# A change to a kernel

A Trainium2 kernel in Tile. Each change is traced through the code before it is run; then its result is given, and at the end why.

## The inputs

From the reference program:

~~~python
D_MODEL = 1024
BATCH = 1
SEQ = 2048
DEPTH = 1
A_HEADS = 8
A_HEAD_DIM = 64
A_WIDTH = A_HEADS * A_HEAD_DIM
DILATED_PATTERNS = ((128, 1), (512, 4), (2048, 16))
BLOCK = 128
B_HEADS = 8
B_NOPE_DIM = 64
B_ROPE_DIM = 32
B_V_DIM = 64
B_WIDTH = B_HEADS * B_V_DIM
Q_LORA_RANK = 256
KV_LORA_RANK = 128
ROPE_THETA = 10000.0
MIX_WIDTH = A_WIDTH + B_WIDTH
IN_SPLITS = (A_WIDTH, A_WIDTH, A_WIDTH, A_WIDTH, Q_LORA_RANK, KV_LORA_RANK, B_ROPE_DIM, B_WIDTH)
IN_WIDTH = A_WIDTH * 4 + Q_LORA_RANK + KV_LORA_RANK + B_ROPE_DIM + B_WIDTH
LN_EPS = 1e-5
RMS_EPS = 1e-6
DEEPNORM_ALPHA = (2 * DEPTH) ** 0.25
DEEPNORM_BETA = (8 * DEPTH) ** -0.25
kernel_name = "hybrid_dilated_mla_deepnorm"
_drawn_inputs = setup_inputs
def setup_inputs(seed: int = 0) -> dict:
    key = jax.random.key(seed)
    ks = jax.random.split(key, 9)
    f32 = jnp.float32
    x = jax.random.normal(ks[0], (BATCH, SEQ, D_MODEL), f32)
    w_in = jax.random.normal(ks[1], (D_MODEL, IN_WIDTH), f32) * D_MODEL ** -0.5
    q_norm_g = 1.0 + 0.02 * jax.random.normal(ks[2], (Q_LORA_RANK,), f32)
    w_uq = jax.random.normal(ks[3], (Q_LORA_RANK, B_HEADS * (B_NOPE_DIM + B_ROPE_DIM)), f32) * Q_LORA_RANK ** -0.5
    kv_norm_g = 1.0 + 0.02 * jax.random.normal(ks[4], (KV_LORA_RANK,), f32)
    w_ukv = jax.random.normal(ks[5], (KV_LORA_RANK, B_HEADS * (B_NOPE_DIM + B_V_DIM)), f32) * KV_LORA_RANK ** -0.5
    w_o = jax.random.normal(ks[6], (MIX_WIDTH, D_MODEL), f32) * (MIX_WIDTH ** -0.5) * DEEPNORM_BETA
    ln_g = 1.0 + 0.02 * jax.random.normal(ks[7], (D_MODEL,), f32)
    ln_b = 0.02 * jax.random.normal(ks[8], (D_MODEL,), f32)
    return {"x": x, "w_in": w_in, "q_norm_g": q_norm_g, "w_uq": w_uq, "kv_norm_g": kv_norm_g,
            "w_ukv": w_ukv, "w_o": w_o, "ln_g": ln_g, "ln_b": ln_b}
def setup_inputs(seed=0):
    import zlib
    import numpy as np
    out = dict(_drawn_inputs(seed))
    spreads = {}
    factors = {'q_norm_g': 8.0, 'w_uq': 2.702, 'kv_norm_g': 8.0, 'ln_g': 2.862, 'ln_b': 2.991}
    for name, (base, spread) in spreads.items():
        noise = np.random.default_rng([zlib.crc32(name.encode()), seed]).standard_normal(out[name].shape)
        drawn = base * np.exp(spread * noise) if base else spread * noise
        out[name] = __import__('jax').numpy.asarray(drawn.astype(out[name].dtype))
    for name, factor in factors.items():
        out[name] = (out[name] * factor).astype(out[name].dtype)
    return out
~~~

## The kernel

This version passes the check below. Parts that the changes do not touch are left out, as marked.

~~~python
from collections import deque
from contextlib import ExitStack
import numpy as np
import concourse.bass as bass
import concourse.tile as tile
from concourse import mybir
F32 = mybir.dt.float32
F32R = mybir.dt.float32r
BF16 = mybir.dt.bfloat16
AF = mybir.ActivationFunctionType
ALU = mybir.AluOpType
AX = mybir.AxisListType
PSUM = bass.MemoryType.PSUM
DRAM = bass.MemoryType.DRAM
P = 128
S = 2048
D = 1024
KT = D // P
NC = 4
CH = S // NC
NB = S // P
HEADS = 8
PAIRS = HEADS // 2
NEG = -1.0e30
LN_EPS = 1e-5
RMS_EPS = 1e-6
HOLD = 10
UQE = 20
SCB = 4
GFIRST = 4
GPAUSE = 6
LEAD = 33
TS = 0.36
T2 = 0.4
G2 = 1
OB = 2
LEAD4 = 98
ALPHA = 2.0 ** 0.25
SCALE_B = 96.0 ** -0.5
INV_FREQ = [
    "0x1.0000000000000p+0", "0x1.1feb340000000p-1", "0x1.43d1360000000p-2", "0x1.6c310e0000000p-3",
    "0x1.99999a0000000p-4", "0x1.ccab860000000p-5", "0x1.030dc40000000p-5", "0x1.235a720000000p-6",
    "0x1.47ae140000000p-7", "0x1.7089380000000p-8", "0x1.9e7c6e0000000p-9", "0x1.d22a500000000p-10",
    "0x1.0624de0000000p-10", "0x1.26d42c0000000p-11", "0x1.4b96be0000000p-12", "0x1.74eea60000000p-13",
]
MT = {"cq": (0, 1), "ckv": (2,), "ak": (3, 4, 5, 6), "aq": (7, 8, 9, 10), "ag": (11, 12, 13, 14), "bg": (15, 16, 17, 18)}
NMT = 19
DBG = None
def f32(ap):
    return ap.bitcast(F32)
def dma(eng, out, in_):
    out, in_ = (f32(t) if t.dtype == F32R else t for t in (out, in_))
    eng.dma_start(out=out, in_=in_)
def strip(ap):
    return ap.rearrange("p (r i) -> p i r", r=16)
def flat(ap):
    return ap
def nat(ap):
    return ap.rearrange("p (i r) -> p i r", r=16)
def n1(t, n, m=1):
    return t[:, n * P : (n + m) * P]
def n2(t, c, v, m=1):
    return t[:, c * CH : (c + m) * CH].rearrange("p (j v) -> p v j", v=4)[:, v]
def n3(t, r):
    return t.rearrange("p (j r) -> p r j", r=16)[:, r]
def s1(t, n, m=1):
    c, b = n // 4, n % 4
    return t[:, c * CH : (c + 1) * CH].rearrange("p (r b i) -> p b r i", r=16, b=4)[:, b : b + m]
def s2(t, c, v, m=1):
    return t.rearrange("p (c u v i) -> p v c u i", c=4, u=4, v=4)[:, v, c : c + m]
def s3(t, r):
    return t.rearrange("p (c r i) -> p r c i", c=4, r=16)[:, r]
class Order:
    def __init__(self, tc):
        self.tc = tc
        self.prev = None
        self.side = deque()
        self.every = 1.0
        self.debt = 0.0
    def _pin(self, ins):
        if self.prev is not None:
            self.tc.add_manual_dep(
                ins.ins, self.prev.name,
                mybir.DependencyInfo(mybir.DependencyClass.NoSync, mybir.DependencyReason.DATA), reason="order")
        self.prev = ins.ins
    def matmul(self, out, lhsT, rhs, start, stop):
        self._pin(self.tc.nc.tensor.matmul(out, lhsT, rhs, start=start, stop=stop))
    def transpose(self, out, in_, ident):
        self._pin(self.tc.nc.tensor.transpose(out, in_, ident))
    def plan(self, work, span):
        self.flush()
        self.side = deque(work)
        self.every = span / max(1, len(work))
        self.debt = 0.0
    def tick(self, units=1.0):
        self.debt += units
        while self.side and self.debt >= self.every:
            self.debt -= self.every
            self.side.popleft()()
    def flush(self):
        while self.side:
            self.side.popleft()()
class InOrder:
    def __init__(self, tc, engine):
        self.tc, self.engine, self.prev = tc, engine, None
    def __getattr__(self, name):
        def call(*args, **kwargs):
            ins = getattr(self.engine, name)(*args, **kwargs)
            if self.prev is not None:
                self.tc.add_manual_dep(
                    ins.ins, self.prev.name,
                    mybir.DependencyInfo(mybir.DependencyClass.NoSync, mybir.DependencyReason.DATA), reason="order")
            self.prev = ins.ins
            return ins
        return call
def body(ctx, tc, a, out):
    nc = tc.nc
    pe, act = Order(tc), InOrder(tc, nc.scalar)
    dram = ctx.enter_context(tc.tile_pool(name="dram", bufs=1, space=DRAM))
    def scratch(name, shape):
        return dram.tile(shape, F32, name=name)
# ... lines 122 to 133 left out
    mixd = scratch("mixd", [D, S])
    mdr = scratch("mdr", [PAIRS, 3, 2, S])
    nmd = scratch("nmd", [PAIRS, 2, S])
    sums = scratch("sums", [2 * PAIRS * NC, 2, CH])
    const = ctx.enter_context(tc.tile_pool(name="const", bufs=1))
    ident = const.tile([P, P], F32, name="ident")
    dma(nc.scalar, out=ident, in_=a["ident"])
    identb = const.tile([P, P], BF16, name="identb")
    nc.vector.tensor_copy(identb, ident)
    ones = const.tile([P, 64], F32, name="ones")
    nc.vector.memset(ones, 1.0)
    msk = const.tile([P, 3, 512], BF16, name="msk")
    mxb = const.tile([P, 512], BF16, name="mxb")
    bigp = ctx.enter_context(tc.tile_pool(name="bigp", bufs=1))
    def big(shape, dt, name):
        return bigp.tile(shape, dt, tag="big", name=name, bufs=16)
    def three(o, lh, ll, rh, rl, n):
        seq = [(lh, rh), (ll, rh), (lh, rl)]
        for k in range(n):
            for s, (l, r) in enumerate(seq):
                pe.matmul(o, l(k), r(k), start=(k == 0 and s == 0), stop=(k == n - 1 and s == 2))
                yield
    def run(gen):
        for _ in gen:
            pe.tick()
    def drain(gen):
        for _ in gen:
            pass
# ... lines 162 to 164 left out
        def rows(h):
            return slice((2 * p + h) * 64, (2 * p + h) * 64 + 64)
        def kx(h):
            t = d["KX", h] = big([P, S], F32R, "KX")
            dma(sync, out=t[0:64, :], in_=akh[rows(h), :])
            dma(sync, out=t[64:128, :], in_=akl[rows(h), :])
        def qx(h):
            t = d["QX", h] = big([P, S], F32R, "QX")
            dma(sync, out=t[0:64, :], in_=aql[rows(h), :])
            dma(sync, out=t[64:128, :], in_=aqh[rows(h), :])
        def ky(h):
            t = d["KY", h] = big([67, S], F32R, "KY")
            dma(sync, out=t[0:64, :], in_=akh[rows(h), :])
            dma(sync, out=t[64:67, :], in_=ali[2 * p + h, 0:3, :])
        def qy(h):
            t = d["QY", h] = big([67, S], F32R, "QY")
            dma(sync, out=t[0:64, :], in_=aqh[rows(h), :])
            dma(sync, out=t[64:66, :], in_=ali[2 * p + h, 3:5, :])
            dma(sync, out=t[66:67, :], in_=nmd[p, h : h + 1, :])
        def vb():
            t = d["vb"] = big([P, NB, P], F32, "vb")
            for c in range(4):
                dma(sync, out=t[:, 4 * c : 4 * c + 4, :],
                    in_=av.rearrange("(c j v) d -> c j v d", c=4, v=4)[c, :, :, cols])
        def vc():
            t = d["vc"] = big([P, NB, P], F32, "vc")
            dma(sync, out=t, in_=av.rearrange("(j r) d -> j r d", r=16)[:, :, cols])
        def va():
            t = d["va"] = room()
            dma(sync, out=t, in_=av.rearrange("(n p) d -> p n d", p=P)[:, :, cols])
        return d, [lambda h=h, f=f: f(h) for h in range(2) for f in (kx, qx, ky, qy)] + [vb, vc, va]
    with ExitStack() as p1:
        wp = p1.enter_context(tc.tile_pool(name="wp", bufs=2))
        ps = p1.enter_context(tc.tile_pool(name="ps", bufs=1, space=PSUM))
        xt = [[[big([P, 4, CH], F32R, f"x{w}{c}{g}") for g in range(2)] for w in "hl"] for c in range(NC)]
        def xh(c, k):
            return xt[c][0][k // 4][:, k % 4, :]
        def xl(c, k):
            return xt[c][1][k // 4][:, k % 4, :]
        def mm():
            return ps.tile([P, CH], F32, tag="mm", name="mm", bufs=6)
        def load_w(j, pool=None, tags=("wh", "wl"), parts=1):
            pool = pool or wp
            h = pool.tile([P, KT, P], F32R, tag=tags[0], name="wh")
            l = pool.tile([P, KT, P], F32R, tag=tags[1], name="wl")
            n = KT // parts
            for i in range(parts):
                ks = slice(i * n, (i + 1) * n)
                t = wp.tile([P, KT, P], F32, tag="ws", name="ws")
                dma(nc.sync, out=t[:, ks], in_=a["wi"][j][:, ks])
                nc.scalar.copy(h[:, ks], t[:, ks])
                nc.gpsimd.tensor_sub(l[:, ks], t[:, ks], f32(h[:, ks]))
            return h, l
        def m_tile(w, c):
            o = mm()
            run(three(o, lambda k: w[0][:, k, :], lambda k: w[1][:, k, :],
                      lambda k: xh(c, k), lambda k: xl(c, k), KT))
            return o
        def spill(st, o, hi_d, lo_d, rows, cols, scale=1.0):
            h = st.tile([P, CH], F32R, tag="hi", name="hi")
            l = st.tile([P, CH], F32R, tag="lo", name="lo")
            act.mul(h, o, scale)
            nc.vector.scalar_tensor_tensor(out=l, in0=o, scalar=scale, in1=f32(h), op0=ALU.mult, op1=ALU.subtract)
            dma(nc.sync, out=hi_d[rows, cols], in_=h)
            dma(nc.sync, out=lo_d[rows, cols], in_=l)
        def spill_times(st, o, r, hi_d, lo_d, rows, cols):
            t = st.tile([P, CH], F32, tag="sc", name="sc", bufs=SCB)
            nc.vector.tensor_mul(t, o, r)
            spill(st, t, hi_d, lo_d, rows, cols)
        def spill_q(st, o, rows, cols):
            h = st.tile([P, CH], F32R, tag="hi", name="hi")
            l = st.tile([P, CH], F32R, tag="lo", name="lo")
            hs = st.tile([P, CH], F32R, tag="sc", name="hs", bufs=SCB)
            nc.scalar.copy(h, o)
            nc.vector.tensor_sub(strip(l), nat(o), nat(f32(h)))
            nc.gpsimd.tensor_copy(strip(hs), nat(f32(h)))
            dma(nc.sync, out=aqn[rows, cols], in_=h)
            dma(nc.sync, out=aqh[rows, cols], in_=hs)
            dma(nc.sync, out=aql[rows, cols], in_=l)
        def keys(st, i, w):
            for c in range(NC):
                spill(st, m_tile(w, c), akh, akl, slice(i * P, (i + 1) * P), slice(c * CH, (c + 1) * CH))
        with ExitStack() as p1a:
            sm = p1a.enter_context(tc.tile_pool(name="sm", bufs=1))
            st = p1a.enter_context(tc.tile_pool(name="sta", bufs=2))
            def load_x(c):
                st = {}
                def load(k):
                    st[k] = sm.tile([P, 2, CH], F32, tag="xs", name="xs", bufs=2)
                    dma(nc.sync, out=st[k], in_=a["xs"][c][:, k : k + 2, :])
                def split(k, i):
                    t = st[k][:, i, :]
                    act.copy(xh(c, k + i), t)
                    eng = nc.vector if c == 0 or k + i == 7 else nc.gpsimd
                    eng.tensor_sub(xl(c, k + i), t, f32(xh(c, k + i)))
                loads = [lambda k=k: load(k) for k in range(0, KT, 2)]
                return loads, [lambda k=k, i=i: split(k, i) for k in range(0, KT, 2) for i in range(2)]
# ... lines 262 to 268 left out
            gain = sm.tile([P, 3], F32, name="gain")
            dma(act, out=gain, in_=a["gain"])
            onq = sm.tile([P, 1], F32, name="onq")
            nc.vector.memset(onq, 1.0)
            late = deque()
            for c in range(NC):
# ... lines 275 to 278 left out
                for j in range(3):
                    o = m_tile(w3[j], c)
                    q = sm.tile([P, CH], F32, tag="sq", name="sq", bufs=2)
# ... lines 282 to 285 left out
                    if j != 1:
                        v = ps.tile([1, CH], F32, tag="nm", name="nm", bufs=2)
                    def square_sum(j=j, cols=cols, v=v, q=q):
                        pe.matmul(v, onq, q, start=(j != 1), stop=(j != 0))
                        if j:
                            t = sm.tile([1, CH], F32, tag="ssq", name="ssq")
                            act.copy(t, v)
                            dma(nc.sync, out=ssq[j - 1 : j, cols], in_=t)
# ... lines 294 to 297 left out
        krp = krs_.enter_context(tc.tile_pool(name="krp", bufs=1))
        kr = krp.tile([P, NB, 32], F32, name="kr")
        rkv = krp.tile([P, NB], F32, name="rkv")
        def inverse_roots():
            v = krp.tile([P, 2, NB], F32, name="msq")
# ... lines 303 to 306 left out
            r = krp.tile([P, 2, NB], F32, name="rrt")
# ... lines 308 to 315 left out
        with ExitStack() as p1v:
            vp = p1v.enter_context(tc.tile_pool(name="vp", bufs=1))
            st = p1v.enter_context(tc.tile_pool(name="stv", bufs=1))
            wvs = []
            for hf in range(2):
                wv = [vp.tile([P, KT, 272], F32R, name=f"{t}{hf}") for t in ("vh", "vl")]
                for k in range(0, KT, 2):
                    t = wp.tile([P, KT * P], F32, tag="ws", name="wu")
# ... lines 324 to 330 left out
            for hf in range(2):
# ... lines 332 to 334 left out
                for n in range(NB):
# ... lines 336 to 338 left out
                    run(three(o[:, 0:272], lambda k: xh(c, k)[:, blk], lambda k: xl(c, k)[:, blk],
                              lambda k: wv[0][:, k, :], lambda k: wv[1][:, k, :], KT))
                    lo, w = (0, 272) if hf == 0 else (272, 240)
                    v = st.tile([P, CH], F32, tag="v", name="v", bufs=2)
                    nc.vector.tensor_copy(v[:, 0:w], o[:, 0:w])
# ... lines 344 to 346 left out
        def load_up(pool, name, cols):
            h = pool.tile([P, cols], F32R, name=name + "h")
            l = pool.tile([P, cols], F32R, name=name + "l")
            for s in range(0, cols, 512):
                t = wp.tile([P, KT * P], F32, tag="ws", name="wu")
                dma(nc.sync, out=t[:, 0:512], in_=a[name][:, s : s + 512])
                nc.scalar.copy(h[:, s : s + 512], t[:, 0:512])
                nc.gpsimd.tensor_sub(l[:, s : s + 512], t[:, 0:512], f32(h[:, s : s + 512]))
            return h, l
        def load_cn(pool, j, c, bufs):
            cols = slice(c * CH, (c + 1) * CH)
            h = pool.tile([P, CH], F32R, tag=f"ch{j}", name="ch", bufs=bufs)
            dma(nc.sync, out=h, in_=cnh[j * P : (j + 1) * P, cols])
            l = pool.tile([P, CH], F32R, tag=f"cl{j}", name="cl", bufs=bufs)
            dma(nc.sync, out=l, in_=cnl[j * P : (j + 1) * P, cols])
            return h, l
        with ExitStack() as p1k:
            up = p1k.enter_context(tc.tile_pool(name="upk", bufs=1))
            st = p1k.enter_context(tc.tile_pool(name="stk", bufs=3))
            for h in range(4):
                cols = slice(h * CH, (h + 1) * CH)
                af = st.tile([5 * HEADS, CH], F32, tag="v", name="af", bufs=2)
                dma(nc.sync, out=af, in_=a["ali"][:, cols])
                ar = st.tile([5 * HEADS, CH], F32R, tag="hi", name="ar")
# ... lines 371 to 373 left out
            cosk = up.tile([P, NB, 32], F32, name="cosk")
            dma(nc.scalar, out=cosk, in_=a["cosk"])
            sink = up.tile([P, NB, 32], F32, name="sink")
            dma(nc.scalar, out=sink, in_=a["sink"])
            krs = st.tile([P, NB, 32], F32, tag="sc", name="krs", bufs=SCB)
            nc.gpsimd.tensor_mul(krs[:, :, 0:16], kr[:, :, 16:32], sink[:, :, 0:16])
            nc.gpsimd.tensor_mul(krs[:, :, 16:32], kr[:, :, 0:16], sink[:, :, 16:32])
            nc.gpsimd.tensor_mul(kr, kr, cosk)
            nc.gpsimd.tensor_add(kr, kr, krs)
            third = load_w(MT["ak"][2])
            keys(st, 1, second)
            def ukv(c):
                cols = slice(c * CH, (c + 1) * CH)
                ck = []
                def load():
                    ck.append(load_cn(up, 2, c, 2))
                    r = up.tile([P, CH], F32, tag="rk", name="rk", bufs=2)
                    dma(nc.sync, out=r, in_=rms[1, cols].partition_broadcast(P))
                    ck.append(r)
                def up_k(m):
                    ckh, ckl = ck[0]
                    o = mm()
                    drain(three(o, lambda k: wukv[0][:, m * P : (m + 1) * P], lambda k: wukv[1][:, m * P : (m + 1) * P],
                                lambda k: ckh, lambda k: ckl, 1))
                    spill_times(st, o, ck[1], knh, knl, slice(m * P, (m + 1) * P), cols)
                def up_v(b):
# ... lines 400 to 404 left out
                    v = st.tile([P, CH], F32, tag="v", name="v", bufs=2)
                    n = 4 * c + b
                    if b % 2:
                        act.mul(v, o, rkv[:, n : n + 1])
                    else:
                        nc.vector.tensor_scalar_mul(v, o, rkv[:, n : n + 1])
                    dma(nc.sync, out=bv[(4 * c + b) * P : (4 * c + b + 1) * P, :], in_=v)
                def rot():
                    o = mm()
                    for b in range(4):
                        pe.transpose(o[0:32, b * P : (b + 1) * P], kr[:, 4 * c + b, :], ident)
                    h = st.tile([P, CH], F32R, tag="hi", name="kh")[0:32, :]
                    l = st.tile([P, CH], F32R, tag="lo", name="kl")[0:32, :]
                    act.copy(h, o[0:32, :])
                    nc.vector.tensor_sub(l, o[0:32, :], f32(h))
                    dma(nc.sync, out=krh[:, cols], in_=h)
                    dma(nc.sync, out=krl[:, cols], in_=l)
# ... lines 422 to 425 left out
            for c in range(NC):
                items += work[c][1][:2] + ([work[c + 1][0]] if c + 1 < NC else []) + work[c][1][2:]
            pe.plan(items, 8 * 24 - 6)
            fourth = load_w(MT["ak"][3])
# ... lines 430 to 434 left out
        with ExitStack() as p1q:
            up = p1q.enter_context(tc.tile_pool(name="upq", bufs=1))
            st = p1q.enter_context(tc.tile_pool(name="stq", bufs=2))
            wuq = load_up(up, "wuq", 1536)
            def uq(c):
                cols = slice(c * CH, (c + 1) * CH)
                pre, rot = [], {}
                def load():
                    pre.extend([load_cn(up, 0, c, 2), load_cn(up, 1, c, 2)])
                    for n in ("cosq", "sinq"):
                        t = up.tile([P, CH], F32, tag=n, name=n)
                        dma(nc.sync, out=t, in_=a[n][:, cols])
                        pre.append(t)
                def up_q(m):
                    cn, (cos, sin), r = pre[0:2], pre[2:4], pre[4]
# ... lines 450 to 456 left out
                    t = st.tile([P, CH], F32, tag="sc", name="rr", bufs=SCB)
                    nc.vector.tensor_mul(t, o, r)
                    s = st.tile([P, CH], F32, tag="sc", name="rsh", bufs=SCB)
                    nc.vector.stream_shuffle(out=s, in_=t, mask=[(i_ + 16) % 32 for i_ in range(32)])
                    nc.gpsimd.tensor_mul(s, s, sin)
                    nc.gpsimd.tensor_mul(t, t, cos)
                    nc.gpsimd.tensor_add(t, t, s)
                    rot[m] = t
                def spill_rot(m):
                    spill(st, rot[m], qrh, qrl, slice((m - 4) * P, (m - 3) * P), cols)
                def load_r():
                    r = up.tile([P, CH], F32, tag="rq", name="rq")
                    dma(nc.sync, out=r, in_=rms[0, cols].partition_broadcast(P))
                    pre.append(r)
                up4, up5, *ups = (lambda m=m: up_q(m) for m in (4, 5, 0, 1, 2, 3))
                return load, [load_r, up4, ups[0], lambda: spill_rot(4), up5, ups[1], lambda: spill_rot(5), *ups[2:]]
            for i in range(4):
                w = nxt
                if i < 3:
                    nxt = load_w(MT["aq"][i + 1])
                else:
                    gate_w = load_w(MT["ag"][0])
                if i == 1:
# ... lines 480 to 482 left out
                    for c in range(NC):
                        items += work[c][1][:3] + ([work[c + 1][0]] if c + 1 < NC else []) + work[c][1][3:]
                    pe.plan(items, 3 * 4 * 24 - UQE)
                for c in range(NC):
                    spill_q(st, m_tile(w, c), slice(i * P, (i + 1) * P), slice(c * CH, (c + 1) * CH))
            pe.flush()
        with ExitStack() as p1g:
            gp = p1g.enter_context(tc.tile_pool(name="gp", bufs=1))
            bias = gp.tile([P, 12, 256], F32, name="bias")
            perm = gp.tile([P, 2, P], F32, name="perm")
            def pause():
                pass
            def guard(p):
                todo, tiles = [], []
                def load():
                    kh = gp.tile([P, S], F32R, tag="kh", name="kh")
                    dma(nc.sync, out=kh, in_=akh[p * P : (p + 1) * P, :])
                    qh = gp.tile([P, S], F32R, tag="qh", name="qh")
                    dma(nc.sync, out=qh, in_=aqn[p * P : (p + 1) * P, :])
                    tiles.extend((kh, qh, gp.tile([P, 3, 32], F32, tag="m", name="m", bufs=2)))
                    fill(*tiles)
                def fill(kh, qh, m):
                    for h in range(2):
                        e = 2 * p + h + 4
                        k, q = (t[64 * h : 64 * h + 64, :] for t in (kh, qh))
                        for n in range(16):
                            w = 1 if n == 0 else 2
                            todo.append((n1(q, n), n1(k, n + 1 - w, w), w * P, e, m[:, 0, (n % 4) * 8 + h * 4 + n // 4 :]))
                        for v in range(4):
                            for c in range(4):
                                w = 1 if c == 0 else 2
                                todo.append((n2(q, c, v), n2(k, c + 1 - w, v, w), w * P, e - 2, m[:, 1, v * 8 + h * 4 + c :]))
                        for r in range(16):
                            todo.append((n3(q, r), n3(k, r), P, e - 4, m[:, 2, h * 16 + r :]))
                def block(g):
                    o = ps.tile([P, 512], F32, tag="nm", name="mx", bufs=2)
                    for i, (q, k, n, e, dst) in enumerate(todo[g : g + 2]):
                        pe.matmul(o[:, i * 256 : i * 256 + n], q, k, start=True, stop=True)
                    for i, (q, k, n, e, dst) in enumerate(todo[g : g + 2]):
                        oi = o[:, i * 256 : i * 256 + n]
                        nc.vector.tensor_tensor_reduce(
                            out=oi, in0=oi, in1=bias[:, e, 256 - n : 256], scale=1.0,
                            scalar=-3.0e38, op0=ALU.add, op1=ALU.max, accum_out=dst[:, 0:1])
                def last():
                    m = tiles[2]
                    o = mm()
                    for pat in range(3):
                        pe.transpose(o[0:32, pat * P : (pat + 1) * P], m[:, pat, :],
                                     ident if pat == 2 else perm[:, pat, :])
                    t = gp.tile([32, 3, P], F32, tag="mt", name="mt")
                    nc.scalar.mul(t, o[0:32, 0 : 3 * P].rearrange("p (a b) -> p a b", a=3), -1.0)
                    dst = mdr[p, 0].rearrange("h (c r b i) -> b (h c) r i", c=4, r=16, b=4)
                    for b in range(4):
                        dma(nc.sync, out=dst[b], in_=t[b * 8 : b * 8 + 8, 0, :].rearrange("p (r i) -> p r i", i=8))
                    dst = mdr[p, 1].rearrange("h (c u v i) -> v (h c) u i", c=4, u=4, v=4)
                    for v in range(4):
                        dma(nc.sync, out=dst[v], in_=t[v * 8 : v * 8 + 8, 1, :].rearrange("p (u i) -> p u i", u=4))
                    dst = mdr[p, 2].rearrange("h (c r i) -> h r c i", c=4, r=16)
                    for h in range(2):
                        dma(nc.sync, out=dst[h], in_=t[h * 16 : h * 16 + 16, 2, :].rearrange("p (c i) -> p c i", c=4))
                    u = gp.tile([32, 3, P], F32, tag="mu", name="mu")
                    dma(nc.sync, out=u, in_=mdr[p].rearrange("a h (s j) -> (h s) a j", j=P))
                    nm = gp.tile([32, P], F32R, tag="nmx", name="nmx")
# ... lines 546 to 554 left out
            for n, (i, c) in enumerate(seq):
                if n % 4 == 0 and n < 28:
                    w[n // 4 + 1] = load_w(gates[n // 4 + 1])
                if n == 0:
                    work = [guard(p) for p in range(PAIRS)]
                    work[0][0]()
                    dma(nc.sync, out=bias, in_=a["bias"])
                    dma(nc.sync, out=perm, in_=a["perm"])
                if n == 12:
                    nc.vector.memset(mxb[:, 0:384], 0.0)
                    for dst, src, w_ in [(msk[:, k, :], a["mst"][:, k, :], 512) for k in range(3)] + [(mxb[:, 384:512], a["mxm"], 128)]:
                        t = gp.tile([P, CH], F32, tag="v", name="mst", bufs=3)
                        dma(nc.sync, out=t[:, 0:w_], in_=src)
                        nc.gpsimd.tensor_copy(dst, t[:, 0:w_])
                if n == GFIRST:
                    items = []
                    for p, (_, blocks, last) in enumerate(work):
                        items += blocks + ([work[p + 1][0]] if p + 1 < PAIRS else []) + [pause] * 3 + [last]
                        items += [pause] * GPAUSE
                    pe.plan(items, (30 - GFIRST) * 24 - 1)
                o = m_tile(w[i], c)
                g = gp.tile([P, CH], F32, tag="v", name="g", bufs=3)
                nc.scalar.activation(g, o, AF.Silu)
                dma(nc.sync, out=gat[i * P : (i + 1) * P, c * CH : (c + 1) * CH], in_=g)
                for k in {25: range(4), 27: range(4, 8), 29: range(8, 10)}.get(n, ()):
                    loads[k]()
            pe.flush()
    sp = InOrder(tc, nc.sync)
    with ExitStack() as p24:
        ep = p24.enter_context(tc.tile_pool(name="ep", bufs=1))
        ps = p24.enter_context(tc.tile_pool(name="ps2", bufs=1, space=PSUM))
        def exps():
            return ep.tile([P, 512], F32, tag="e", name="e", bufs=10)
        def spsum():
            return ps.tile([P, 512], F32, tag="s", name="s", bufs=4)
        def xpsum(name):
            return ps.tile([P, 512], F32, tag="x", name=name, bufs=4 - OB)
        due = []
        def later(units, f):
            due.append([units, f])
        def go_on(w):
            for d in due:
                d[0] -= w
            for d in [d for d in due if d[0] <= 0]:
                due.remove(d)
                d[1]()
        held = []
        def chain(stream, g, three=False):
            stream = list(stream)
            for n in range(0, len(stream), g):
                two = stream[n : n + g]
                for s_, r_, w in two:
                    s_(w)
                    go_on(w)
                finish()
                for s_, r_, w in two:
                    pe.tick(w * (1 - 2 * (TS if three else T2)))
                    held.append(r_)
        def finish():
            while held:
                held.pop(0)()
# ... lines 616 to 622 left out
        def pv(o, vt, items, es, first, last):
            for i, (of, blk, lo, hi) in enumerate(items):
                for h in range(2):
                    pe.matmul(of(o[64 * h : 64 * h + 64, :]), vt[:, blk, 64 * h : 64 * h + 64], es[h][:, lo:hi],
                              start=(first and i == 0), stop=(last and i == len(items) - 1))
        def divide(acc, cols, y, view, i, then):
            l = xpsum("l")
            for h in range(2):
                pe.matmul(l[64 * h : 64 * h + 64, :], ones, acc[h][:, cols], start=True, stop=True)
            t = ep.tile([P, 512], F32, tag="e", name="ls", bufs=10)
            act.copy(t, l)
            u = ep.tile([P, 8], F32, tag="u", name="u", bufs=2)
            for h in range(2):
                dma(act, out=u[64 * h : 64 * h + 64, :], in_=t[64 * h : 64 * h + 1, :])
            r = ep.tile([P, 512], F32, tag="r", name="r", bufs=2)
            def invert():
                nc.vector.reciprocal(u, u)
                dma(sp, out=sums[i].rearrange("h (p j) -> (h p) j", j=8), in_=u)
                later(1.5, spread)
            def spread():
                dma(sp, out=r, in_=sums[i].unsqueeze(1).to_broadcast([2, 64, CH]))
                later(1.5, finish)
            def finish():
                nc.vector.tensor_mul(view(y), view(y), r if view is flat else strip(r))
                later(1, then)
            later(1, invert)
        def attend(p, d):
            acc, osum = [], []
            def scores(h, which, blocks):
# ... lines 652 to 654 left out
                for kq in ("X", "Y"):
                    kt_, qt = d["K" + kq, h], d["Q" + kq, h]
                    off = 0
                    for i, (kf, qf, w) in enumerate(blocks):
                        pe.matmul(s[:, off : off + w], kf(kt_), qf(qt), start=False,
                                  stop=(kq == "Y" and i == len(blocks) - 1))
                        off += w
                e = exps()
                act.activation(e[:, 0:n], s[:, 0:n], AF.Exp, scale=0.125)
                return e
            stream = []
            def unit(specs, finish):
                es, box = [], []
                def s_(i, w):
                    es.append([])
                    for h in range(2):
                        es[i].append(scores(h, specs[i][0], specs[i][1]))
                        pe.tick(w * T2)
                def r_(i):
                    if i == 0:
                        box.append(ps.tile([P, 512], F32, tag="o", name="o", bufs=OB))
                    pv(box[0], d[specs[i][3]], specs[i][2], es[i], i == 0, i == len(specs) - 1)
                    if i == len(specs) - 1:
                        finish(box[0], es)
                for i in range(len(specs)):
                    stream.append((lambda w, i=i: s_(i, w), lambda i=i: r_(i), 1.0))
            for v in range(4):
                t1 = (1, [(K2(0, v), Q2(0, v, 2), 256), (K2(2, v), Q2(2, v, 2), 256)],
                      [(cut(0, 256), v, 0, 256), (cut(256, 512), 8 + v, 256, 512)], "vb")
                t2 = (1, [(K2(1, v), Q2(1, v, 2), 256), (K2(3, v), Q2(3, v, 1), 128)],
                      [(cut(128, 384), 4 + v, 0, 256), (cut(384, 512), 12 + v, 256, 384)], "vb")
                t3 = (2, [(K3(4 * u + v), Q3(4 * u + v), 128) for u in range(4)],
                      [((lambda o_, u=u: o_.rearrange("p (c u i) -> p u c i", c=4, u=4)[:, u]), 4 * u + v,
                        u * 128, (u + 1) * 128) for u in range(4)], "vc")
                def finish(o, es, v=v):
                    if v == 0:
                        acc.extend(ep.tile([P, S], F32, tag="acc", name="acc", bufs=2) for _ in range(2))
                        osum.extend(ep.tile([P, 512], F32, tag="osum", name="osum", bufs=5) for _ in range(4))
                    for h in range(2):
                        dst = acc[h].rearrange("p (c u v i) -> p v c u i", c=4, u=4, v=4)[:, v]
                        x1, x2 = (e[h].rearrange("p (c u i) -> p c u i", c=4, u=4) for e in es[0:2])
                        x3 = es[2][h].rearrange("p (u c i) -> p c u i", c=4, u=4)
                        nc.gpsimd.tensor_add(dst, x1, x3)
                        nc.gpsimd.tensor_add(dst[:, 1:4], dst[:, 1:4], x2[:, 0:3])
                    ov = o.rearrange("p (c u i) -> p c u i", c=4, u=4)
                    for c in range(4):
                        dst = osum[c].rearrange("p (u v i) -> p v u i", u=4, v=4)[:, v]
                        nc.vector.tensor_copy(dst, ov[:, c])
                unit([t1, t2, t3], finish)
            for c in range(4):
                n = 4 * c
                t1 = (0, [(K1(n), Q1(n, 2), 256), (K1(n + 2), Q1(n + 2, 2), 256)],
                      [(cut(0, 256), n, 0, 256), (cut(256, 512), n + 2, 256, 512)], "va")
                t2 = (0, [(K1(n + 1), Q1(n + 1, 2), 256), (K1(n + 3), Q1(n + 3, 1), 128)],
                      [(cut(128, 384), n + 1, 0, 256), (cut(384, 512), n + 3, 256, 384)], "va")
                if c:
                    t2[1].append((K1(n - 1), Q1(n, 1), 128))
                    t2[2].append((cut(0, 128), n - 1, 384, 512))
                def finish(o, es, c=c):
                    for h in range(2):
                        dst = acc[h][:, c * CH : (c + 1) * CH].rearrange("p (r b i) -> p b r i", r=16, b=4)
                        x1, x2 = (e[h].rearrange("p (b r i) -> p b r i", b=4, r=16) for e in es)
                        nc.vector.tensor_add(dst, dst, x1)
                        nc.vector.tensor_add(dst[:, 1:4], dst[:, 1:4], x2[:, 0:3])
                        if c:
                            nc.vector.tensor_add(dst[:, 0], dst[:, 0], x2[:, 3])
                    dst = osum[c].rearrange("p (r b i) -> p b r i", r=16, b=4)
                    nc.vector.tensor_add(dst, dst, o.rearrange("p (b r i) -> p b r i", b=4, r=16))
                    later(1, lambda: epilogue(c))
                unit([t1, t2], finish)
            def epilogue(c):
                cols = slice(c * CH, (c + 1) * CH)
                g = ep.tile([P, 512], F32, tag="g", name="g", bufs=3)
                dma(sp, out=g, in_=gat[p * P : (p + 1) * P, cols])
                nc.vector.tensor_mul(nat(g), strip(osum[c]), nat(g))
                divide(acc, cols, g, nat, p * NC + c,
                       lambda: dma(sp, out=mixd[p * P : (p + 1) * P, cols], in_=g))
            return stream
        def load_k2(p, h):
            t = big([P, S], F32R, "k2")
            ks[p, 2, h] = t
            dma(sp, out=t[0:64, :], in_=knh[(2 * p + h) * 64 : (2 * p + h) * 64 + 64, :])
            dma(sp, out=t[64:128, :], in_=krh.unsqueeze(0).to_broadcast([2, 32, S]))
        def load_k1(p, h):
            t = big([P, S], F32R, "k1")
            ks[p, 1, h] = t
            rows = slice((2 * p + h) * 64, (2 * p + h) * 64 + 64)
            dma(sp, out=t[0:64, :], in_=knh[rows, :])
            dma(sp, out=t[64:128, :], in_=knl[rows, :])
        def load_v(p):
            t = big([P, NB, P], F32, "vl")
            ks[p, "v"] = t
            dma(sp, out=t, in_=bv.rearrange("(n p) d -> p n d", p=P)[:, :, p * P : (p + 1) * P])
        def load_k3():
            t = big([P, S], F32R, "k3")
            ks[3] = t
            for h in range(2):
                dma(sp, out=t[64 * h : 64 * h + 32, :], in_=krl)
                dma(sp, out=t[64 * h + 32 : 64 * h + 33, :], in_=ali[0, 1:2, :])
        def load_q(p, Q):
            cols = slice(Q * CH, (Q + 1) * CH)
            t = big([P, 4, CH], F32R, "ql")
            q3 = ep.tile([P, CH], F32R, tag="q3", name="q3", bufs=4)
            n, r = slice(p * P, (p + 1) * P), slice(p * 64, (p + 1) * 64)
            for rows, hs, src in ((slice(0, 64), slice(2, 4), qnh[n]), (slice(64, 96), slice(2, 4), qrh[r]),
                                  (slice(96, 128), slice(2, 4), qrl[r]), (slice(0, 64), slice(0, 2), qnl[n]),
                                  (slice(64, 128), slice(0, 2), qnh[n])):
                dma(sp, out=t[rows, hs, :], in_=src[:, cols].rearrange("(h d) s -> d h s", h=2))
            for h in range(2):
                dma(sp, out=q3[64 * h : 64 * h + 32, :], in_=qrh[(2 * p + h) * 32 : (2 * p + h) * 32 + 32, cols])
            return [t[:, 0, :], t[:, 1, :]], [t[:, 2, :], t[:, 3, :]], q3
        steps = [(p, Q) for p in range(PAIRS) for Q in range(NC)]
        ks, qs = {}, {}
        def guard3(i):
            p, Q = steps[i]
            box = {}
            def load():
                qs[i] = load_q(p, Q)
                box["m"] = ep.tile([P, 8, 4], F32, tag="m", name="m3", bufs=2)
            def one(h, j, kc):
                q2, k2, m = qs[i][1], [ks[p, 2, h] for h in range(2)], box["m"]
                n = 512 if kc < Q else (j + 1) * 128
                o = xpsum("mx")
                pe.matmul(o[:, 0:n], q2[h][:, j * 128 : (j + 1) * 128], k2[h][:, kc * CH : kc * CH + n],
                          start=True, stop=True)
                dst = m[:, h * 4 + j, kc : kc + 1]
                if kc < Q:
                    nc.vector.tensor_reduce(out=dst, in_=o, op=ALU.max, axis=AX.X)
                else:
                    nc.vector.tensor_tensor_reduce(
                        out=o[:, 0:n], in0=o[:, 0:n], in1=mxb[:, 512 - n : 512], scale=1.0, scalar=-3.0e38,
                        op0=ALU.add, op1=ALU.max, accum_out=dst)
                if (h, j, kc) == (1, 3, Q):
                    box["r"] = ep.tile([P, 8], F32, tag="mr", name="mr", bufs=2)
                    nc.vector.tensor_reduce(out=box["r"], in_=m[:, :, 0 : Q + 1], op=ALU.max, axis=AX.X)
            def last():
                q3 = qs[i][2]
                o = xpsum("tr3")
                pe.transpose(o[0:8, 0:P], box["r"], ident)
                t = ep.tile([8, P], F32R, tag="mt", name="mt3", bufs=2)
                act.mul(t, o[0:8, 0:P], -1.0)
                for h in range(2):
                    dma(act, out=q3[64 * h + 32 : 64 * h + 33, :].rearrange("p (s j) -> p s j", j=P),
                        in_=t[h * 4 : h * 4 + 4, :])
            units = [lambda h=h, j=j, kc=kc: one(h, j, kc) for h in range(2) for j in range(4) for kc in range(Q + 1)]
            return load, units, last
        def attend3(i, first=None):
            p, Q = steps[i]
            q1, q2, q3 = qs[i]
            k1, k2 = ([ks[p, x, h] for h in range(2)] for x in (1, 2))
            k3, v = ks[3], first or ks[p, "v"]
            acc = [ep.tile([P, CH], F32, tag="osum", name="ac", bufs=5) for h in range(2)]
            box = []
            last = 4 * Q + 3
            tiles = [[] for _ in range(last + 1)]
            def span(kb):
                j = max(0, kb - 4 * Q)
                return j * 128, 512 - j * 128
            def s_(kb, w):
# ... lines 814 to 823 left out
                        pe.tick(w * TS)
                for h in range(2):
                    b = 64 * h
                    pe.matmul(ss[h][:, 0:n], k3[b : b + 33, kc], q3[b : b + 33, lo:512], start=False, stop=True)
                pe.tick(w * TS)
                for h in range(2):
                    e = exps()
                    act.activation(e[:, 0:n], ss[h][:, 0:n], AF.Exp, scale=SCALE_B)
                    tiles[kb].append(e)
            def r_(kb):
                lo, n = span(kb)
                if kb == 0:
                    box.append(ps.tile([P, 512], F32, tag="o", name="o3", bufs=OB))
                o = box[0]
                es = tiles[kb]
                for h in range(2):
                    pe.matmul(o[64 * h : 64 * h + 64, lo:512], v[:, kb, 64 * h : 64 * h + 64], es[h][:, 0:n],
                              start=(kb == 0), stop=(kb == last))
                for h in range(2):
                    eng = nc.vector if kb % 3 == 2 else nc.gpsimd
                    if kb == 1:
                        if lo:
                            eng.tensor_copy(acc[h][:, 0:lo], tiles[0][h][:, 0:lo])
                        eng.tensor_add(acc[h][:, lo:512], tiles[0][h][:, lo:512], es[h][:, 0:n])
                    elif kb:
                        eng.tensor_add(acc[h][:, lo:512], acc[h][:, lo:512], es[h][:, 0:n])
                if kb == last:
                    later(1.5, epilogue)
            def epilogue():
                cols = slice(Q * CH, (Q + 1) * CH)
                rows = slice(512 + p * P, 512 + (p + 1) * P)
                g = ep.tile([P, 512], F32, tag="g", name="g3", bufs=3)
                dma(sp, out=g, in_=gat[rows, cols])
                nc.vector.tensor_mul(g, box[0], g)
                divide(acc, slice(0, CH), g, flat, (PAIRS + p) * NC + Q,
                       lambda: dma(sp, out=mixd[rows, cols], in_=g))
            return [(lambda w, kb=kb: s_(kb, w), lambda kb=kb: r_(kb), span(kb)[1] / 512) for kb in range(last + 1)]
        weight = [4 * Q + 2.5 for _, Q in steps]
        total = sum(weight)
        work = deque()
        for i, (p, Q) in enumerate(steps):
            load, units, last = guard3(i)
            head = [load]
            if Q == 0 and p:
                head = [lambda p=p: load_k2(p, 0), lambda p=p: load_k2(p, 1), load]
            for n, f in enumerate(head):
                work.insert(max(0, len(work) - 9 + 2 * n), f)
            work.extend(units[:3])
            if i:
                work.append(hold)
            work.extend(units[3:])
            hold = last
        work.append(hold)
        count = len(work)
        done = 0
        def ahead(units):
            nonlocal done
            n = int(np.interp(units, (0, sum(weight[:3]) - 2, total - weight[-1] - 2), (LEAD, LEAD4, count))) - done
            done += n
            return [work.popleft() for _ in range(n)]
        def room():
            return ep.tile([P, NB, P], F32, tag="va", name="va")
        cur, loads = load_pair(0, sp, room)
        cur.update(first)
        later(2, loads[-1])
        for p in range(PAIRS):
            stream = attend(p, cur)
            if p + 1 < PAIRS:
                cur, loads = load_pair(p + 1, sp, room)
                for t, f in zip((1, 2, 3, 4, 5, 6, 13, 14, 20, 20, 26), loads):
                    later(t, f)
                chain(stream, G2)
            else:
                for t, f in ((1, lambda: load_k2(0, 0)), (2, lambda: load_k2(0, 1)), (9, load_k3),
                             (11, lambda: load_k1(0, 0)), (13, lambda: load_k1(0, 1))):
                    later(t, f)
                chain(stream[:HOLD], G2)
                pe.plan(ahead(0), len(stream) - HOLD)
                chain(stream[HOLD:], G2)
        vf = ep.tile([P, 4, P], F32, tag="e", name="vf", bufs=10)
        dma(sp, out=vf, in_=bv.rearrange("(n p) d -> p n d", p=P)[:, 0:4, 0:P])
        load_v(0)
        wo = [[], []]
        def load_wo(g):
            for hl in range(2):
                wo[hl].append(big([P, 2, D], F32R, "wo"))
            t = ep.tile([P, 2, D], F32, tag="acc", name="wos", bufs=2)
            dma(sp, out=t, in_=a["wo"][:, 2 * g : 2 * g + 2, :])
            def split(k, cs):
                h, l = (wo[hl][g][:, k, cs] for hl in range(2))
                act.copy(h, t[:, k, cs])
                nc.gpsimd.tensor_sub(l, t[:, k, cs], f32(h))
            for x in range(4):
                later(2.5 + x / 2, lambda x=x: split(x // 2, slice(x % 2 * 512, x % 2 * 512 + 512)))
        def load_mix(g):
            t = ep.tile([P, KT, 256], F32, tag="va", name="mf") if g == 0 else big([P, KT, 256], F32, "mf")
            dma(sp, out=t, in_=mixd.rearrange("(k p) s -> p k s", p=P)[:, :, g * 256 : (g + 1) * 256])
            h = big([P, KT, 256], F32R, "mh")
            l = ep.tile([P, KT, 256], F32R, tag="acc", name="ml", bufs=2) if g == 0 else big([P, KT, 256], F32R, "ml")
            def split(k):
                act.copy(h[:, k : k + 2], t[:, k : k + 2])
                nc.gpsimd.tensor_sub(l[:, k : k + 2], t[:, k : k + 2], f32(h[:, k : k + 2]))
            for k in range(0, KT, 2):
                later(3 + k / 4, lambda k=k: split(k))
            return h, l
        def load_rows(n):
            t = (big([P, 2, D], F32, "xz") if n % 2 else ep.tile([P, 2, D], F32, tag="acc", name="xz", bufs=2))
            dma(sp, out=t[:, 0, :], in_=a["x"][n * P : (n + 1) * P, :])
            return t
        units = 0
        for i, (p, Q) in enumerate(steps):
            units += weight[i]
            pe.plan(ahead(units), weight[i])
            if Q == 3 and p + 1 < PAIRS:
                for t, f in ((1, lambda p=p: load_k1(p + 1, 0)), (3, lambda p=p: load_k1(p + 1, 1)),
                             (5, lambda p=p: load_v(p + 1))):
                    later(t, f)
            if i == len(steps) - 3:
                for t, g in ((0.5, 0), (2.5, 1), (5.5, 2), (9, 3)):
                    later(t, lambda g=g: load_wo(g))
            if i == len(steps) - 1:
                mix = []
                later(1, lambda: mix.append(load_mix(0)))
                later(8, lambda: mix.append(load_rows(0)))
            chain(attend3(i, None if i else vf), 2, True)
        finish()
        lns = {}
        for n in ("lng", "lnb"):
            for hf in range(2):
                t = ep.tile([P, CH], F32, tag="q3", name=n, bufs=4)
# ... lines 954 to 956 left out
        def norm(n, t, stt):
            z = t[:, 1, :]
            mv = ep.tile([P, 2], F32, tag="mv", name="mv", bufs=2)
            nc.vector.bn_aggr(out=mv, in_=stt)
            rs = ep.tile([P, 2], F32, tag="rs4", name="rs4", bufs=2)
# ... lines 962 to 970 left out
            for hf in range(2):
                fs = slice(hf * CH, (hf + 1) * CH)
                eng = nc.vector if hf else nc.gpsimd
                act.activation(z[:, fs], z[:, fs], AF.Identity, bias=rs[:, 1:2], scale=rs[:, 0:1])
                eng.tensor_mul(z[:, fs], z[:, fs], lns["lng", hf])
                eng.tensor_add(z[:, fs], z[:, fs], lns["lnb", hf])
                dma(sp, out=out[n * P : (n + 1) * P, fs], in_=z[:, fs])
        for g in range(8):
            mh, ml = cur
            for b in range(2):
                n = 2 * g + b
                t = xz
                if n + 1 < NB:
                    xz = load_rows(n + 1)
                if b == 0 and g < 7:
                    cur = load_mix(g + 1)
                blk = slice(b * P, (b + 1) * P)
                stt = ep.tile([P, 2, 6], F32, tag="st", name="st4", bufs=2)
# ... lines 989 to 1002 left out
def constants():
# ... lines 1004 to 1011 left out
    c["cosq"], c["sinq"] = np.tile(cos.T, (4, 1)), np.tile(sin.T, (4, 1))
# ... lines 1013 to 1018 left out
    for q in (j1, j2, j):
        cur = np.where(j[:, None] <= q[None, :], 0.0, NEG)
        prev = np.where(j[:, None] >= q[None, :], 0.0, NEG)
        st.append(np.concatenate([cur, cur if q is j else prev] * 2, 1))
    c["mst"] = np.stack(st, 1)
    c["mxm"] = np.where(j[:, None] >= j[None, :], 0.0, NEG)
# ... lines 1025 to 1053 left out
def kernel(**inputs):
    import concourse.bacc as bacc
    from concourse.bass_utils import run_bass_kernel_spmd
    arrays = {**layout(**inputs), **constants()}
    nc = bacc.Bacc("TRN2", target_bir_lowering=False, num_devices=1)
    aps = {k: nc.dram_tensor(k, v.shape, mybir.dt.from_np(v.dtype), kind="ExternalInput").ap() for k, v in arrays.items()}
    out = nc.dram_tensor("out_0_dram", (S, D), F32, kind="ExternalOutput").ap()
    with tile.TileContext(nc) as tc, ExitStack() as ctx:
        body(ctx, tc, aps, out)
    r = run_bass_kernel_spmd(nc, [arrays], core_ids=[0])
    return r.results[0]["out_0_dram"].reshape(1, S, D)
~~~

## The check

Each version is built for the chip and then run in the instruction-level simulator with its race detector on. The run must end, and the outputs must be finite and agree with the reference within bounds. A version can fail by a data race, a semaphore race, a deadlock, NaN or inf, wrong values, a read of memory that it has not written, or a refusal by the build. The simulator fills memory that was never written with NaN and refuses most reads of bytes that still belong to an earlier tile. Tile gives a tile its slot at its first write; tiles of one tag take their slots in the order in which the code first writes them, while other ready work may be reordered; a deadlock over slots is found when the kernel is built.

## Change 1, to the kernel above

~~~diff
--- before.py
+++ after.py
@@ -24,16 +24,19 @@
 NEG = -1.0e30
 LN_EPS = 1e-5
 RMS_EPS = 1e-6
-HOLD = 10
+HOLD = 12
 UQE = 20
 SCB = 4
 GFIRST = 4
 GPAUSE = 6
-LEAD = 33
+LEAD = 28
 TS = 0.36
 T2 = 0.4
 G2 = 1
-OB = 2
+WP = 0
+WL = 1
+OB = 1
+EPD = 0.1
 LEAD4 = 98
 ALPHA = 2.0 ** 0.25
 SCALE_B = 96.0 ** -0.5
@@ -583,12 +586,15 @@
     with ExitStack() as p24:
         ep = p24.enter_context(tc.tile_pool(name="ep", bufs=1))
         ps = p24.enter_context(tc.tile_pool(name="ps2", bufs=1, space=PSUM))
+        px_ = p24.enter_context(ExitStack())
+        px = px_.enter_context(tc.tile_pool(name="px", bufs=1, space=PSUM))
+        xb = 2
         def exps():
             return ep.tile([P, 512], F32, tag="e", name="e", bufs=10)
         def spsum():
             return ps.tile([P, 512], F32, tag="s", name="s", bufs=4)
         def xpsum(name):
-            return ps.tile([P, 512], F32, tag="x", name=name, bufs=4 - OB)
+            return px.tile([P, 512], F32, tag="x", name=name, bufs=xb)
         due = []
         def later(units, f):
             due.append([units, f])
@@ -672,7 +678,7 @@
                         pe.tick(w * T2)
                 def r_(i):
                     if i == 0:
-                        box.append(ps.tile([P, 512], F32, tag="o", name="o", bufs=OB))
+                        box.append(px.tile([P, 512], F32, tag="o", name="o", bufs=2))
                     pv(box[0], d[specs[i][3]], specs[i][2], es[i], i == 0, i == len(specs) - 1)
                     if i == len(specs) - 1:
                         finish(box[0], es)
@@ -714,10 +720,11 @@
                     for h in range(2):
                         dst = acc[h][:, c * CH : (c + 1) * CH].rearrange("p (r b i) -> p b r i", r=16, b=4)
                         x1, x2 = (e[h].rearrange("p (b r i) -> p b r i", b=4, r=16) for e in es)
-                        nc.vector.tensor_add(dst, dst, x1)
-                        nc.vector.tensor_add(dst[:, 1:4], dst[:, 1:4], x2[:, 0:3])
+                        eng = nc.gpsimd if h < WP or (h < WL and p == PAIRS - 1) else nc.vector
+                        eng.tensor_add(dst, dst, x1)
+                        eng.tensor_add(dst[:, 1:4], dst[:, 1:4], x2[:, 0:3])
                         if c:
-                            nc.vector.tensor_add(dst[:, 0], dst[:, 0], x2[:, 3])
+                            eng.tensor_add(dst[:, 0], dst[:, 0], x2[:, 3])
                     dst = osum[c].rearrange("p (r b i) -> p b r i", r=16, b=4)
                     nc.vector.tensor_add(dst, dst, o.rearrange("p (b r i) -> p b r i", b=4, r=16))
                     later(1, lambda: epilogue(c))
@@ -833,7 +840,7 @@
             def r_(kb):
                 lo, n = span(kb)
                 if kb == 0:
-                    box.append(ps.tile([P, 512], F32, tag="o", name="o3", bufs=OB))
+                    box.append(px.tile([P, 512], F32, tag="o", name="o3", bufs=4 - xb))
                 o = box[0]
                 es = tiles[kb]
                 for h in range(2):
@@ -848,7 +855,7 @@
                     elif kb:
                         eng.tensor_add(acc[h][:, lo:512], acc[h][:, lo:512], es[h][:, 0:n])
                 if kb == last:
-                    later(1.5, epilogue)
+                    later(EPD, epilogue)
             def epilogue():
                 cols = slice(Q * CH, (Q + 1) * CH)
                 rows = slice(512 + p * P, 512 + (p + 1) * P)
@@ -900,6 +907,11 @@
                 chain(stream[:HOLD], G2)
                 pe.plan(ahead(0), len(stream) - HOLD)
                 chain(stream[HOLD:], G2)
+        if OB == 1:
+            finish()
+            px_.close()
+            px = px_.enter_context(tc.tile_pool(name="px3", bufs=1, space=PSUM))
+            xb = 3
         vf = ep.tile([P, 4, P], F32, tag="e", name="vf", bufs=10)
         dma(sp, out=vf, in_=bv.rearrange("(n p) d -> p n d", p=P)[:, 0:4, 0:P])
         load_v(0)
~~~

### Trace

1. The diff, hunk by hunk.
 - Constants: `HOLD` 10→12, `LEAD` 33→28, `OB` 2→1; new `WP`, `WL`, `EPD`.
 - PSUM: a new pool `px` takes tag `x` (`xb`=2 slots) and tag `o`; `ps2` keeps tag `s` (4 slots).
 - `attend`: `o` comes from `px`, bufs 2.
 - `attend`, block phase: for p=3, h=0 the adds into `acc` move to GpSimd.
 - `attend3`: `o3` has bufs `4 - xb`; its epilogue is delayed by `EPD`=0.1.
 - Between the phases: `finish()`, close `px`, open `px3`, `xb`=3. This also moves when the held `r_` calls of the last attend stream are written.

2. PSUM count. First phase: 4 `s` + 2 `x` + 2 `o` = 8 banks. After the switch: 4 + 3 + 1 = 8. `xpsum` reads `px` and `xb` at call time, so the rebinding reaches it. Lines 989 to 1002 are left out and their tags are unseen. The printed sums fit the 8 banks the Trainium skill gives.

3. Does a closed `px` tile get used later? Attend's `box[0]` is last read in its local `finish`, called from the last `r_`. The body-level `finish()` empties `held` before the close. `mx`, `tr3` and `l` are each consumed inside the call that makes them. Only `t`, `u`, `r` and `g` outlive `divide`, all from `ep`. Nothing reaches back into the closed pool.

4. GpSimd adds. `dst`, `x1` and `x2` are SBUF views of `acc` and `e`, F32, with the same dimension count as the GpSimd adds in the strided phase. The PSUM read of `o` stays on `nc.vector`. The operands are legal.

5. `HOLD`/`LEAD`. The stream has 4*3 + 4*2 = 20 units. Work list: load1, load0, 8 units of step 0 and the first units of step 1 put hold0 at index 13; hold1 is at 31, hold2 at 57, hold3 at 93. `ahead` releases 28, then 38 at 2.5 units, 64 at 9, and at least 98 at 19.5. Each `plan` flushes the previous portion, so 28 > 13, 38 > 31, 64 > 57 and 98 > 93. Every guard is written before its `attend3`.

6. Big slots around unit 12: ten tiles of the last pair, then k2, k2, k3, k1, ql1, ql0 make 16. The second k1 comes at 13 and needs `vb` or `vc`, last read by `r_(11)`, which follows nothing that needs that k1. The former order also had this k1 as the seventh new tile.

7. `o3` with one slot. The last `r_` of step i runs in the first `finish()` of step i+1 and queues the epilogue at 0.1. The next `s_` has w of at least 0.5 even for Q=0, so `go_on` writes the epilogue, with its read of `box[0]`, before the following `finish()` writes the new `o3`. The order holds.

8. The explicit `finish()` also pulls the last block's epilogue forward. Does tag `g`, with `bufs=3`, still suffice? Let t count units passed to `go_on`, all 1.0 in the attend stream. Groups are pairs, and `r_` of a pair runs after the next pair's `s_`.
 - c=0: `r_(12)`, `r_(13)` run at t=16, and `later(1, lambda: epilogue(c))` fires at 17. Inside `divide`: invert at 18, spread (1.5) at 20, then its local finish due 1.5 later, nominally 21.5, and `then` one more unit after that.
 - c=1: `r_` at 18, epilogue at 19.
 - c=2: `r_(16)`, `r_(17)` at 20, epilogue due at 21.
 - c=3, before the change: `r_(18)`, `r_(19)` ran after two `s_` of `attend3(0)`, t=21.75.
 - c=3, now: the added `finish()` runs them at t=20, with no `go_on` in between, so its epilogue is also due at 21.

9. At t=21 (`s_(0)` of `attend3(0)`, w = 512/512 = 1), `go_on` fires epilogue(2) and epilogue(3) in one pass. Each runs `dma(sp, out=g, in_=gat[...])`, the first write of its `g`. Live then: c0, c1 and c2, filling all three slots; c3 is the fourth.
 c0's remaining accesses: its local finish has 0.5 left at t=21. The weights of `attend3(0)` are 1, 0.75, 0.5, 0.25, so the multiply by `r` is written at 21.75, and `dma(sp, out=mixd[...], in_=g)` at 22.75 or later. c1 and c2 store later still.

10. Can the store of c0 overtake the load of c3? `sp = InOrder(tc, nc.sync)`, and `dma` calls `eng.dma_start`, so every call gets a manual dependency on the previous one. The load of c3's `g` stands earlier in this chain than the store reading c0's `g`. The load needs a slot; a slot is released only after all accessors of c0, c1 or c2, and each of these has its store behind the load. This is a closed cycle, and the freedom to reorder ready work does not open it.

11. Check against the old timing, since three slots passed there. For p<3, epilogue(3) is queued after the `go_on` at t=22 and fires at 23, where c0's `then`, queued during t=22, stands first in `due`. For p=3, c0's finish fires at 21.75 and `then` is queued within that `go_on`; epilogue(3) is queued just after it, also for one unit. Both fire together, the store first. Three slots were exactly enough, and the added `finish()` removes that margin.

12. Other tags at t=21. `u` has 2 slots: c0's and c1's last uses are written at 18 and 20, so c2 and c3 fit. `r` is first written in spread, hence later. Tag `x` is consumed at once. Only `g` overflows.

13. Forecast: one finding, certain on every schedule, since pinned sync-queue order and three `g` slots form a cycle at the seam between the phases. It should be found while slots are assigned at build, before any simulated value. The PSUM repartition itself looks sound. A deadlock is expected.

Verdict before the run: it deadlocks (chance of passing: 5 in 100).

### Result

The version deadlocked.

~~~text
DeadlockException: Deadlock detected!
Tile g_8392 (needed by I-8393, InstDMACopy from kernel.py::111) is waiting for a slot of tag 'g' (without tag= or offset=, a tile's tag is its name) of pool 'ep' (bufs=3); all of that tag's slots are held by g_8134, g_8233, g_8323.
Tile o3_8610 (needed by I-8611, InstMatmult from kernel.py::90) is waiting for a slot of tag 'o' of pool 'px3' (bufs=1); all of that tag's slots are held by o3_8475.
If the tiles on a line above must be live at the same time, raise bufs= for their tag or give some of them another tag.
  line 1073, in kernel: with tile.TileContext(nc) as tc, ExitStack() as ctx:
~~~

## Trying a fix

Steps 9 and 10 hold: g_8392, epilogue(3)'s load, precedes on sync the store freeing one of g_8134, g_8233, g_8323; o3_8610 waits behind it. G2 = 1 moves step 8's dates, not its conclusion. Delay only the seam's epilogue(3); c0's store falls at 22.25.

~~~diff
--- before.py
+++ after.py
@@ -728,5 +728,5 @@
                     dst = osum[c].rearrange("p (r b i) -> p b r i", r=16, b=4)
                     nc.vector.tensor_add(dst, dst, o.rearrange("p (b r i) -> p b r i", b=4, r=16))
-                    later(1, lambda: epilogue(c))
+                    later(3 if c == 3 and p == PAIRS - 1 else 1, lambda: epilogue(c))
                 unit([t1, t2], finish)
             def epilogue(c):
~~~

Queued at 20 for 3 units, epilogue(3) fires at 23.5, after c0's store; only c1 and c2 then hold g. Step 0's epilogue follows at 25.5, with c1 and c2 stored. The e, u, r and osum counts still fit: osum holds one late sum and two new accumulators in five slots. No space is added. The left-out phase 4 lines and their PSUM tags remain the main risk. Chance of passing: 85 in 100.

The patched version passed the check.

The pass confirms that delaying the seam's `epilogue(3)` cures the fault, and that the `o3` wait was only its consequence; the patched version was not run on a chip. "Steps 9 and 10 hold" is too wide: `epilogue(2)` fires at 20, not in one pass with `epilogue(3)`. Given up is `epilogue(3)` at 21; it fires at 23.5. A fourth `g` slot, if space allows, would be another place; it was not run.

## Why change 1 failed

A slot must not wait on an access that is pinned behind its next claimant. The rule follows from `bufs=3` on tag `g` and from the order that `sp = InOrder(tc, nc.sync)` adds.

Before the change, `r_(19)` of the last pair ran at t=21.75, so `epilogue(3)` fired at 23.5, after c0's store at 22.25. That delay protected the three slots.

On a chip. The build stops while the instructions are being ordered, so no program exists and nothing reaches a chip.

The trace in hindsight. The forecast was right. Steps 8 to 10 decided it: the cause is right, several counts are not.
Step 3, "Only `t`, `u`, `r` and `g` outlive `divide`": `t` does not; its last reads, the copies into `u`, are written inside `divide`.
Step 6, "needs `vb` or `vc`, last read by `r_(11)`": `vb` is last read by `r_(10)`, and only `vc` by `r_(11)`.
Step 8, "Groups are pairs": attend uses `G2 = 1`. `r_(13)`, `r_(15)`, `r_(17)` run at 15, 17, 19, not 16, 18, 20. So c0's epilogue, invert, spread and local finish come at 16, 17, 19 and 21, not 17, 18, 20 and "nominally 21.5". Before the change only `r_(19)` waited until 21.75; `r_(18)` ran at 20 in both versions.
Step 9, "fires epilogue(2) and epilogue(3) in one pass": they fire at 20 and 21; c0's multiply is at 21, not "21.75", and its store at 22.25, not "at 22.75 or later".
Step 11, "fires at 23": for p<3 it is 22. "Both fire together" for p=3: the store comes at 22.25, `epilogue(3)` at 23.5; the exact fit is at p<3.
Step 12, "written at 18 and 20": 17 and 19.
The patched version keeps step 2's pools and step 7's one-slot `o3`, and its pass bears both out.

To carry over. When a change moves the first write of a tile earlier, as an early drain of held work at a seam between phases does, recount for each rotating tag how many tiles are claimed before the first one's last access is written, using the real group size, and check whether that access is pinned on the same queue behind the next claim.
